# A change to a kernel

A Trainium2 kernel in raw Bass. Each change is traced through the code before it is run; then its result is given, and at the end why.

## The inputs

From the reference program:

~~~python
D_MODEL = 1024
BATCH = 1
SEQ = 256
DEPTH = 2
DEC_BATCH = 8
DEC_SEQ = 1
PAST_LEN = 1024
PAGE_SIZE = 128
N_EVEN = (DEPTH + 1) // 2
N_ODD = DEPTH // 2
MIX_WIDTH = D_MODEL
CONV_CH = MIX_WIDTH // 2
CONV_GROUPS = 8
CONV_W = 3
SGU_CH = MIX_WIDTH // 2
SGU_GROUPS = 4
SGU_GROUP_CH = SGU_CH // SGU_GROUPS
CHUNK = 128
N_HEADS = 16
HEAD_DIM = MIX_WIDTH // N_HEADS
N_KV_HEADS = 4
GROUP = N_HEADS // N_KV_HEADS
ROPE_DIM = HEAD_DIM // 4
ROPE_THETA = 500000.0
IDX_HEADS = 8
IDX_DIM = 64
IDX_ROPE_DIM = IDX_DIM // 4
TOPK_MAX = 256
Q_BLOCK = 64
D_FF = 256 * ((8 * D_MODEL // 3 + 255) // 256)
N_EXPERTS = 8
TOP_K = 2
D_EXPERT = D_MODEL
ALPHA = (2 * DEPTH) ** 0.25
BETA = (8 * DEPTH) ** -0.25
LN_EPS = 1e-5
EVEN_IN = 3 * CONV_CH + 2 * SGU_CH
EVEN_SPLITS = [CONV_CH, 2 * CONV_CH, 3 * CONV_CH, 3 * CONV_CH + SGU_CH]
Q_END = N_HEADS * HEAD_DIM
K_END = Q_END + N_KV_HEADS * HEAD_DIM
V_END = K_END + N_KV_HEADS * HEAD_DIM
QI_END = V_END + IDX_HEADS * IDX_DIM
~~~

The reference program's inputs, by name, type and shape:

~~~text
x_prompt: float32 [1, 256, 1024]
x_sample: float32 [8, 1, 1024]
cache_k: float32 [1, 80, 128, 4, 64]
cache_v: float32 [1, 80, 128, 4, 64]
cache_kidx: float32 [1, 80, 128, 64]
state_conv: float32 [1, 8, 2, 512]
page_table: int32 [8, 8]
ln1_g: float32 [2, 1024]
ln1_b: float32 [2, 1024]
ln2_g: float32 [2, 1024]
ln2_b: float32 [2, 1024]
w_in_even: float32 [1, 1024, 2560]
conv_w: float32 [1, 3, 512]
sgu_ln_g: float32 [1, 512]
sgu_ln_b: float32 [1, 512]
sgu_w: float32 [1, 4, 128, 128]
sgu_b: float32 [1, 4, 128]
w_out_even: float32 [1, 1024, 1024]
ffn_w1: float32 [1, 1024, 2816]
ffn_w3: float32 [1, 1024, 2816]
ffn_w2: float32 [1, 2816, 1024]
w_in_odd: float32 [1, 1024, 2120]
w_out_odd: float32 [1, 1024, 1024]
router_w: float32 [1, 1024, 8]
router_b: float32 [1, 8]
moe_w1: float32 [1, 8, 1024, 1024]
moe_w3: float32 [1, 8, 1024, 1024]
moe_w2: float32 [1, 8, 1024, 1024]
~~~

## The kernel

This version passes the check below. Parts that the changes do not touch are left out, as marked.

~~~python
from contextlib import ExitStack
import numpy as np
import concourse.bass as bass
from concourse import mybir
F32 = mybir.dt.float32
I32 = mybir.dt.int32
U32 = mybir.dt.uint32
ALU = mybir.AluOpType
ACT = mybir.ActivationFunctionType
AX = mybir.AxisListType.X
P = 128
D = 1024
KD = D // P
TP, TS = 256, 8
T = TP + TS
CH = 512
# ... lines 17 to 22 stand in the diff
RUN = 8
TOPK_P, TOPK_S = 64, 256
ALPHA = 4.0 ** 0.25
# ... lines 26 to 28 left out
NSLOT = 6
NB = 4
V_LN1G, V_LN1B, V_LN2G, V_LN2B, V_SG, V_SB, V_CW, NVEC = 0, 16, 32, 48, 64, 68, 72, 84
QI, KI, KK, VV, QQ = 0, 4, 5, 7, 9
ROPED = [QI, QI + 1, QI + 2, QI + 3, KI, KK, KK + 1] + [QQ + c for c in range(KD)]
class Count:
    def __init__(self, sem):
        self.sem, self.base, self.k, self.phase = sem, 0, 0, 0
    def inc(self, ins, by=1):
        ins.then_inc(self.sem, by)
        self.k += by
        return self.base + self.k
    def enter(self, i, per):
        self.start, self.per = self.base + self.k, per
        self.base, self.k, self.phase = self.start + i * per, 0, self.start
    def leave(self, n):
        assert self.k == self.per, (self.k, self.per)
        self.base, self.k = 0, self.start + n * self.per
        self.phase = 0
# ... lines 48 to 54 stand in the diff
        ctx.enter_context(nc.allow_non_contiguous_dma(reason="small tables and packed vectors"))
        def sb(name, shape, dt=F32):
            return ctx.enter_context(nc.sbuf_tensor(name, shape, dt))
        def sem(name):
            return ctx.enter_context(nc.semaphore(name))
        slot = [sb(f"slot{i}", [P, 4096]) for i in range(NSLOT)]
        xT = sb("xT", [P, KD, T])
        rT = sb("rT", [P, KD, T])
        sqT = sb("sqT", [P, KD, T])
# ... lines 64 to 72 stand in the diff
        one8 = sb("one8", [8, P])
        vecraw = sb("vecraw", [NVEC, P])
        vec = sb("vec", [P, NVEC])
# ... lines 76 to 78 left out
        silu = sb("silu", [P, 2, T])
        eps = sb("eps", [P, 1])
# ... lines 81 to 87 left out
        kvs = sb("kvs", [8, 512])
        kit = sb("kit", [P, 3, 64])
        wit = sb("wit", [P, 2, 8])
# ... lines 91 to 104 stand in the diff
        zext = scr[:, 0:4 * 258].rearrange("p (c t) -> p c t", c=4)
        vtok = scr[:, 1040:2064].rearrange("p (t c) -> p t c", t=2)
        wsT = scr[:, 3072:3584].rearrange("p (g i) -> p g i", g=4)
# ... lines 108 to 119 left out
        S = [scr[:, 2048 + 1024 * i:3072 + 1024 * i].rearrange("p (u h s) -> p u h s", u=2, h=2) for i in range(2)]
# ... lines 121 to 130 left out
        lgS = scr[:, 0:1152]
        SS = scr[:, 3072:3072 + 1032]
        bSS = scr[:, 4112:4112 + 1032]
# ... lines 134 to 142 stand in the diff
        slab_in = [sem(f"slab_in{s}") for s in range(NSLOT)]
        pool_consts, causal_w = sem("pool_consts"), sem("causal_w")
        group_done = sem("group_done")
# ... lines 146 to 152 stand in the diff
        z_done, z_t, z_copied = sem("z_done"), sem("z_t"), sem("z_copied")
        rot_done, roped = sem("rot_done"), sem("roped")
        tok_t, tok_copied = sem("tok_t"), sem("tok_copied")
        dots_done, rel_done, rel_used = sem("dots_done"), sem("rel_done"), sem("rel_used")
        sc_causal, bias_done, bias_causal = sem("sc_causal"), sem("bias_done"), sem("bias_causal")
        lg_done, lg_read, exp_done, prob_done = sem("lg_done"), sem("lg_read"), sem("exp_done"), sem("prob_done")
# ... lines 159 to 164 left out
        score_done, new_masked, row_t, row_done = sem("score_done"), sem("new_masked"), sem("row_t"), sem("row_done")
        row_masked, mask_wide, mask_copied = sem("row_masked"), sem("mask_wide"), sem("mask_copied")
        k_in = [sem(f"k_in{i}") for i in range(2)]
        v_in = [sem(f"v_in{i}") for i in range(2)]
        qbd_done, k_t, k_copied = sem("qbd_done"), sem("k_t"), sem("k_copied")
# ... lines 170 to 182 stand in the diff
        EIN_ORDER = (4, 1, 2, 3, 0)
        G_EIN = KD
        G_MIX = G_EIN + 20
        G_EOUT = G_MIX + 4
        G_UP = G_EOUT + KD
# ... lines 188 to 196 stand in the diff
            return v[:, 0], v[:, 1]
        @block.sync
        def _(sp):
            last = [None] * NSLOT
# ... lines 201 to 218 left out
            before = [last[s] for s in S_UP]
# ... lines 220 to 232 left out
            before = [last[s] for s in S_DOWN]
# ... lines 234 to 262 left out
            def load_expert(s, e):
                if s < 4:
                    for v, w in zip(up_views(s), (moe_w1[0], moe_w3[0])):
                        src = w[bass.ds(e, 1), :, 256 * s:256 * s + 256]
                        load(s, v, src.rearrange("e (k p) n -> p (e k) n", p=P))
                else:
                    src = moe_w2[0][bass.ds(e, 1), :, 512 * (s - 4):512 * (s - 4) + 512]
                    load(s, slab(s, KD, 512), src.rearrange("e (k p) n -> p (e k) n", p=P))
# ... lines 271 to 280 left out
            sp.dma_start(kv(v_p), ktv[:, :, 256:512]).then_inc(kv_stored, 16)
            sp.dma_start(ki_p[0, 0].rearrange("(t p) d -> p t d", p=P), kit[:, 0:2, :]).then_inc(kv_stored, 16)
            sp.dma_start(k_s[0, :, 0].rearrange("b h d -> b (h d)"), kvs[:, 0:256]).then_inc(kv_stored, 16)
            sp.dma_start(v_s[0, :, 0].rearrange("b h d -> b (h d)"), kvs[:, 256:512]).then_inc(kv_stored, 16)
            sp.dma_start(ki_s[0, :, 0], kit[0:8, 2, :]).then_inc(kv_stored, 16)
# ... lines 286 to 300 stand in the diff
        def _(pool):
            pool.memset(ones[:], 1.0 / D).then_inc(pool_consts, 1)
# ... lines 303 to 309 stand in the diff
                             (vecraw[16:32], ln1_b.rearrange("l (c p) -> (l c) p", p=P)),
                             (vecraw[32:48], ln2_g.rearrange("l (c p) -> (l c) p", p=P)),
                             (vecraw[48:64], ln2_b.rearrange("l (c p) -> (l c) p", p=P)),
# ... lines 313 to 332 left out
            pool.affine_select(out=wsr, in_=wsr, pattern=[[0, 4], [-1, P]], compare_op=ALU.is_ge, fill=0.0,
                               base=0, channel_multiplier=1).then_inc(causal_w, 1)
            pool.dma_start(conv_s[0, :, 0, :], str_[1:16:2, :]).then_inc(state_stored, 16)
            pool.wait_ge(idx_done, 1)
            kirows = cache_kidx[0].rearrange("n (r s) d -> (n r) (s d)", s=RUN)
            krows = cache_k[0].rearrange("n (r s) h d -> (n r) (s h d)", s=4)
# ... lines 339 to 348 stand in the diff
                pool.indirect_dma_start(out=dst, out_offset=None, in_=vrows,
                                        in_offset=off(0, b)).then_inc(v_in[b % 2], 16)
            for b in range(2):
                gather_ki(b)
            pool.wait_ge(x_ready, 4 + 2 * KD)
# ... lines 354 to 369 left out
            pool.affine_select(out=sc9, in_=sc9, pattern=[[-1, 8]], compare_op=ALU.is_equal, fill=NEG,
                               base=0, channel_multiplier=1).then_inc(new_masked, 1)
            for u in range(2, 2 * TS):
                pool.wait_ge(k_t, 2 * (u - 1))
                gather_k(u)
# ... lines 375 to 380 stand in the diff
            loads = [Count(s) for s in slab_in]
            got = [0]
            def arrived(s, by=16):
                loads[s].k += by
                pe.wait_ge(slab_in[s], loads[s].base + loads[s].k)
            def bank():
                g = done.base + done.k
                if done.phase + done.k >= NB:
                    pe.wait_ge(group_free, g - (NB - 1))
                return ps[(done.phase + done.k) % NB]
            def group(lhs, rhs, n, m=P):
                out = bank()[0:m, 0:T]
                for k in range(n):
                    mm = pe.matmul(out, lhs(k), rhs(k), start=(k == 0), stop=(k == n - 1))
                done.inc(mm)
            def stats(c, n, src, sq, ready):
                if c == 0 and got[0]:
                    pe.wait_ge(var_done, got[0])
                pe.wait_ge(*ready)
                squares[0] += 1
                pe.wait_ge(sq_done, squares[0])
                pe.matmul(ps[4][:, 0:T], ones[:], src[:, c, :], start=(c == 0), stop=(c == n - 1))
                mm = pe.matmul(ps[5][:, 0:T], ones[:], sq[:, c, :], start=(c == 0), stop=(c == n - 1))
                if c == n - 1:
                    mm.then_inc(stats_done, 1)
                    got[0] += 1
            squares = [0]
# ... lines 408 to 420 left out
            for c in range(KD):
                b = bank()
                for t in range(2):
                    pe.transpose(b[:, P * t:P * t + P], xtok[:, t, P * c:P * c + P], ident)
# ... lines 425 to 431 stand in the diff
            mm.then_inc(even_t, 1)
            for g in range(4):
                mm = pe.transpose(ps[7][:, P * g:P * g + P], wsr[:, g, :], ident)
            mm.then_inc(even_t, 1)
            pe.wait_ge(group_free, KD)
# ... lines 437 to 466 left out
            def up(s, xin):
                arrived(s, 32)
                for j in range(2):
                    for v in up_views(s):
                        group(lambda k: v[:, k, P * j:P * j + P], xin, KD)
# ... lines 472 to 533 left out
            for u in range(4):
                t, c0 = u // 2, 2 * (u % 2)
                L = P * (t + 1)
# ... lines 537 to 544 left out
            def logits(u):
                t, c0 = u // 4, 2 * (u % 4)
                L = P * (t + 1)
# ... lines 548 to 672 left out
            pe.wait_ge(x_ready, 4 + 3 * KD)
            for t in range(3):
                m = P if t < 2 else 8
                out = ps[6][0:m, 8 * t:8 * t + 8]
                for k in range(KD):
# ... lines 678 to 719 stand in the diff
            def squares(n, src, ready):
                for c in range(n):
                    act.wait_ge(ready[0], ready[1] + c + 1)
                    act.activation(sqT[:, c, :], src[:, c, :], ACT.Square).then_inc(sq_done, 1)
            def norm(n, dst, src, g, b):
                norms[0] += 1
                act.wait_ge(var_done, norms[0])
                act.activation(rstd[:], var[:], ACT.Sqrt, bias=eps[:, 0:1]).then_inc(std_done, 1)
                for c in range(n):
                    cen[0] += 1
                    act.wait_ge(centred, cen[0])
                    act.activation(dst[:, c, :], src[:, c, :], ACT.Identity, scale=vec[:, g + c:g + c + 1],
                                   bias=vec[:, b + c:b + c + 1]).then_inc(x_ready, 1)
            def silus(n, g0, first):
                for m in range(n):
                    act.wait_ge(group_done, g0 + 2 * m + 1)
                    act.wait_ge(group_free, g0 + 2 * m - 2)
                    act.activation(silu[:, m % 2, :], ps[(first + 2 * m) % NB][:, 0:T], ACT.Silu).then_inc(silu_done, 1)
# ... lines 738 to 744 stand in the diff
            with act.Fori(0, 2) as i:
                silus(10, G_UP + 20 * i, G_UP % NB)
# ... lines 747 to 752 stand in the diff
            for u in range(4):
                L = P * (u // 2 + 1)
# ... lines 755 to 761 left out
            def exps(u):
                L = P * (u // 4 + 1)
                for half in range(2):
                    act.wait_ge(lg_read, 2 * u + half + 1)
                    for c in range(2):
                        col = 4 * (u % 2) + 2 * half + c
                        row_ = S[u % 2][:, half, c, 0:L]
                        ins = act.activation(row_, row_, ACT.Exp, bias=stat[:, col:col + 1],
# ... lines 770 to 814 left out
            for a in range(2):
                act.copy(PTs[:, 4 * a:4 * a + 4, :].rearrange("p r q -> p (r q)"), ps[a][:, :]).then_inc(spt_copied, 1)
            act.copy(PTs[0:8, 8, :], ps[6][0:8, 0:P]).then_inc(spt_copied, 1)
            squares(KD, rT, (group_free, G_OOUT))
# ... lines 819 to 830 stand in the diff
            chain = Count(dchain)
            free = Count(group_free)
            norms = [0]
            def mark(ins):
                return chain.inc(ins)
            def link(ins):
                dve.wait_ge(dchain, chain.inc(ins))
            def filled(ahead=0):
                dve.wait_ge(group_done, free.base + free.k + 1 + ahead)
                return ps[(free.phase + free.k + ahead) % NB]
# ... lines 841 to 844 left out
            def norm(n, src):
                norms[0] += 1
                scale = float(KD // n)
                dve.wait_ge(stats_done, norms[0])
                link(V.tensor_scalar(mean[:], ps[4][:, 0:T], scale, None, ALU.mult))
                link(V.tensor_tensor(var[:], mean[:], mean[:], ALU.mult))
                V.scalar_tensor_tensor(out=var[:], in0=ps[5][:, 0:T], scalar=scale, in1=var[:],
                                       op0=ALU.mult, op1=ALU.subtract).then_inc(var_done, 1)
                dve.wait_ge(std_done, norms[0])
                link(V.reciprocal(rstd[:], rstd[:]))
                at = [mark(V.tensor_tensor(src[:, 0, :], src[:, 0, :], mean[:], ALU.subtract))]
                for c in range(n):
                    if c + 1 < n:
# ... lines 858 to 863 stand in the diff
            V.tensor_copy(vec[:], ps[6][:, 0:NVEC])
            V.tensor_copy(stT, ps[6][:, 128:192].rearrange("p (c n) -> p c n", c=4)).then_inc(even_tc, 1)
# ... lines 866 to 901 left out
            for t in range(2):
                ins = V.tensor_copy(vtok[:, t, :], ps[6 + t][:, :])
# ... lines 904 to 920 left out
            def hidden(m, dst):
                filled(1)
                b = ps[(free.phase + free.k + 1) % NB]
                free.inc(V.tensor_tensor(dst, silu[:, m % 2, :], b[:, 0:T], ALU.mult), 2)
            silus = Count(silu_done)
# ... lines 926 to 934 left out
            for m in range(2):
                silus.k += 1
                dve.wait_ge(silu_done, silus.base + silus.k)
# ... lines 938 to 943 stand in the diff
                n = ROPED[q]
                dve.wait_ge(rot_done, q + 1)
                mark(V.tensor_tensor(mean[:], hT[:, n, :], rope[:, 0, :], ALU.mult))
                link(V.tensor_tensor(var[:], ps[4 + q % 2][:, 0:T], rope[:, 1, :], ALU.mult))
                V.tensor_tensor(hT[:, n, :], mean[:], var[:], ALU.add).then_inc(roped, 1)
# ... lines 949 to 973 left out
            for u in range(4):
                t, c0 = u // 2, 2 * (u % 2)
                L = P * (t + 1)
                for half in range(2):
                    v = 2 * u + half
                    dve.wait_ge(rel_done, v + 1)
                    for c in range(2):
                        wgt = wit[:, t, 2 * (c0 + c) + half:2 * (c0 + c) + half + 1]
                        src = rel[half][:, c, 0:L]
                        if u % 2 == 0 and half == 0 and c == 0:
                            ins = V.tensor_scalar(sc[:, t, 0:L], src, wgt, None, ALU.mult)
# ... lines 985 to 996 left out
            for t in range(2):
                L = P * (t + 1)
# ... lines 999 to 1002 left out
            def masked_logits(u):
                t = u // 4
                L = P * (t + 1)
# ... lines 1006 to 1018 left out
            def probs(u):
                L = P * (u // 4 + 1)
# ... lines 1021 to 1062 left out
            for a in range(2):
# ... lines 1064 to 1068 left out
                ins = V.tensor_reduce(out=score[:, a].rearrange("p r b -> p b r"),
# ... lines 1070 to 1094 left out
            dve.wait_ge(v_used, TS)
            for j in range(2):
                o = ps[4][:, 64 * j:64 * j + 64].rearrange("p (b x) -> p x b", b=8)
                V.tensor_copy(yT[lo, 4 * j:4 * j + 4, TP:T], o[lo, 0:4])
                ins = V.tensor_copy(yT[hi, 4 * j:4 * j + 4, TP:T], o[hi, 4:8])
# ... lines 1100 to 1163 stand in the diff
    rope = np.zeros((2, P, T), np.float32)
    rope[0] = 1.0
# ... lines 1166 to 1179 left out
def kernel(**inputs):
    import concourse.bacc as bacc
    from concourse.bass_utils import run_bass_kernel_spmd
    nc = bacc.Bacc("TRN2", target_bir_lowering=False, num_devices=1)
    arrays = {name: np.ascontiguousarray(inputs[name]) for name in INPUTS}
# ... lines 1185 to 1190 stand in the diff
    return tuple(got.results[0][f"out_{i}"] for i in range(len(OUTPUTS)))
~~~

## The check

Each version is built for the chip and then run in the instruction-level simulator with its race detector on. The run must end, and the outputs must be finite and agree with the reference within bounds. A version can fail by a data race, a semaphore race, a deadlock, NaN or inf, wrong values, a read of memory that it has not written, or a refusal by the build. The simulator fills memory that was never written with NaN and refuses most reads of bytes that still belong to an earlier tile.

## Change 1, to the kernel above

~~~diff
--- before.py
+++ after.py
@@ -17,6 +17,8 @@
 FF = 2816
 KF = FF // P
 NE = 8
+CAP = 112
+ROUNDS = -(-(TP + TS) // CAP)
 PAST, PAGE = 1024, 128
 NPOOL = 80
 NPG = PAST // PAGE
@@ -48,7 +50,7 @@
 def build(nc, x_prompt, x_sample, cache_k, cache_v, cache_kidx, state_conv, page_table,
           ln1_g, ln1_b, ln2_g, ln2_b, w_in_even, conv_w, sgu_ln_g, sgu_ln_b, sgu_w, sgu_b,
           w_out_even, ffn_w1, ffn_w3, ffn_w2, w_in_odd, w_out_odd, router_w, router_b,
-          moe_w1, moe_w3, moe_w2, c_square, c_rope, c_pick,
+          moe_w1, moe_w3, moe_w2, c_square, c_rope, c_pick, x_rows, r_rows,
           y_p, y_s, k_p, v_p, ki_p, conv_p, k_s, v_s, ki_s, conv_s, chunk_s):
     ctx = ExitStack()
     with ctx:
@@ -64,9 +66,10 @@
         hT = sb("hT", [P, KF, T])
         yT = sb("yT", [P, KD, T])
         scr = sb("scr", [P, 6144])
-        kbuf = [sb("kbuf", [P, 4 * 256]), hT[:, 17:21, :].rearrange("p c t -> p (c t)")[:, 0:1024]]
-        kibuf = [sb(f"kibuf{i}", [P, RUN * 64]) for i in range(2)]
-        square = sb("square", [P, 3, P])
+        cache = sb("cache", [P, 2048])
+        kbuf = [cache[:, 0:1024], hT[:, 17:21, :].rearrange("p c t -> p (c t)")[:, 0:1024]]
+        kibuf = [cache[:, 1024 + 512 * i:1536 + 512 * i] for i in range(2)]
+        square = sb("square", [P, 5, P])
         rope = sb("rope", [P, 2, T])
         pick = sb("pick", [8, P])
         ones = sb("ones", [P, P])
@@ -91,14 +94,32 @@
         wiT = sb("wiT", [8, T])
         stat = sb("stat", [P, 24])
         qiB = sb("qiB", [P, 8, 8])
-        rt = sb("rt", [P, 3, 48])
+        lgr = sb("lgr", [P, 3, 8])
+        top = sb("top", [P, 3, 8])
+        mxi = sb("mxi", [P, 3, 8], U32)
+        topi = sb("topi", [P, 3, 8])
+        gate = sb("gate", [P, 4, 3])
+        choice = sb("choice", [P, 3, 3, 8])
+        place = sb("place", [P, 3, 8])
+        tg = sb("tg", [P, 3, 8, 2])
+        rowk = sb("rowk", [P, 3, 2], I32)
+        tmp8 = sb("tmp8", [P, 3, 8])
+        tmp8b = sb("tmp8b", [P, 3, 8])
+        rowf = sb("rowf", [P, 2, 3])
+        cnt = sb("cnt", [P, 4])
+        npass = sb("npass", [1, 1], I32)
         iota8 = sb("iota8", [P, 8])
-        mxi = sb("mxi", [P, 8], U32)
+        iotac = sb("iotac", [P, ROUNDS * CAP])
+        tokg = sb("tokg", [P, ROUNDS * NE + 1, 2])
+        curi = sb("curi", [P, 1], I32)
+        curg = sb("curg", [P, 2])
+        fin = sb("fin", [P, 3, 16])
         mx8p = sb("mx8p", [P, 8])
-        one_cell = sb("one_cell", [1, 2])
         ident = square[:, 0, :]
         rot = square[:, 1, :]
         swap = square[:, 2, :]
+        before = square[:, 3, :]
+        all1 = square[:, 4, :]
         ps = [ctx.enter_context(nc.psum_tensor(f"ps{i}", [P, 512], F32)) for i in range(8)]
         xtok = scr[:, 0:2048].rearrange("p (t d) -> p t d", t=2)
         xstok = scr[0:8, 2048:3072]
@@ -134,9 +155,15 @@
         PTs = scr[:, 0:1152].rearrange("p (r q) -> p r q", r=9)
         st8 = scr[:, 5152:5168]
         mx8 = scr[0:8, 5168:5176]
-        combT = wiT
-        yacc = hT[:, KD:2 * KD, :]
-        ytile = hT[:, 0:12, 0:256]
+        flat = lambda a: a[:].rearrange("p c t -> p (c t)")
+        xrow = flat(hT)[:, 0:3072].rearrange("p (t d) -> p t d", t=3)
+        hg = flat(hT)[:, 3072:3072 + KD * CAP].rearrange("p (c s) -> p c s", c=KD)
+        xgT = flat(hT)[:, 4000:4000 + KD * CAP].rearrange("p (c s) -> p c s", c=KD)
+        xg = flat(rT)[0:CAP, 0:D]
+        orow = flat(yT)[0:CAP, 0:D]
+        sel = scr[:, 0:3 * NE * CAP].rearrange("p (t e s) -> p t e s", t=3, e=NE)
+        res = scr[:, :].rearrange("p (t k d) -> p t k d", t=3, k=2)
+        silug = silu[:].rearrange("p a t -> p (a t)")[:, 0:2 * CAP].rearrange("p (a s) -> p a s", a=2)
         def slab(s, k, n):
             return slot[s][:, 0:k * n].rearrange("p (k n) -> p k n", k=k)
         consts_in, x_in, even_in, idx_in = sem("consts_in"), sem("x_in"), sem("even_in"), sem("idx_in")
@@ -146,7 +173,7 @@
         group_free = sem("group_free")
         silu_done = sem("silu_done")
         even_t, even_tc = sem("even_t"), sem("even_tc")
-        resid_done, sq_done = sem("resid_done"), sem("sq_done")
+        sq_done = sem("sq_done")
         stats_done, var_done, std_done = sem("stats_done"), sem("var_done"), sem("std_done")
         centred, x_ready = sem("centred"), sem("x_ready")
         vt_done, vt_copied = sem("vt_done"), sem("vt_copied")
@@ -170,13 +197,18 @@
         slg_done, slg_copied, slg_t = sem("slg_done"), sem("slg_copied"), sem("slg_t")
         smax_done, sexp_done, sprob_done = sem("smax_done"), sem("sexp_done"), sem("sprob_done")
         spt_done, spt_copied, v_used, so_done = sem("spt_done"), sem("spt_copied"), sem("v_used"), sem("so_done")
-        route_in, route_done, gate_e, comb_done, comb_t, combT_done, comb_wide, comb_ready = (
-            sem("route_in"), sem("route_done"), sem("gate_e"), sem("comb_done"), sem("comb_t"),
-            sem("combT_done"), sem("comb_wide"), sem("comb_ready"))
-        yt_done, yt_copied = sem("yt_done"), sem("yt_copied")
+        route_in, route_done, gate_e = sem("route_in"), sem("route_done"), sem("gate_e")
+        xt_t, xt_copied, rows_stored = sem("xt_t"), sem("xt_copied"), sem("rows_stored")
+        gathers_due = sem("gathers_due")
+        chosen, counted, passes_ready = sem("chosen"), sem("counted"), sem("passes_ready")
+        sel_ready, sel_done, cur_ready = sem("sel_ready"), sem("sel_done"), sem("cur_ready")
+        xg_in, rowk_ready, gb_in = sem("xg_in"), sem("rowk_ready"), sem("gb_in")
+        res_in = [sem(f"res_in{t}") for t in range(3)]
+        zeros_ready, rows_cleared = sem("zeros_ready"), sem("rows_cleared")
+        fvar, fstd, final_ready = sem("fvar"), sem("fstd"), sem("final_ready")
         even_stored, state_stored, kv_stored, y_stored = (
             sem("even_stored"), sem("state_stored"), sem("kv_stored"), sem("y_stored"))
-        dchain = sem("dchain")
+        dchain, tchain = sem("dchain"), sem("tchain")
         block = ctx.enter_context(nc.Block())
         S_EIN, S_EOUT, S_UP, S_UPLAST = (0, 1, 2, 3, 4), (5, 0), (1, 2, 3, 4, 5), 0
         S_DOWN, S_OIN, S_OOUT = (1, 2, 3, 4), (5, 0, 1, 2, 3), (4, 5)
@@ -188,9 +220,9 @@
         G_DOWN = G_UP + 2 * KF
         G_OIN = G_DOWN + KD
         G_OOUT = G_OIN + 18
-        G_COMB = G_OOUT + KD
-        G_MOE = G_COMB + NE
-        G_EXP = 3 * KD
+        G_XG = G_OOUT + KD
+        G_MOE = G_XG + 2
+        G_EXP = KD + 2 + 2
         kdim = "(k p) n -> p k n"
         def up_views(s):
             v = slot[s][:, :].rearrange("p (w k n) -> p w k n", w=2, k=KD)
@@ -286,15 +318,18 @@
             for s in (4, 5):
                 slot_free(s, None)
                 load_expert(s, 0)
-            with sp.Fori(1, NE) as e:
+            sp.wait_ge(passes_ready, 1)
+            n = sp.value_load(npass[0:1, 0:1], min_val=NE, max_val=ROUNDS * NE)
+            with sp.Fori(1, n) as i:
                 for s in range(NSLOT):
-                    sp.wait_ge(group_done, G_MOE + (e - 1) * G_EXP + 4 * (s + 1))
-                    load_expert(s, e)
+                    sp.wait_ge(group_done, G_MOE + (i - 1) * G_EXP + (2 * (s + 1) if s < 4 else KD + 2 + s - 3))
+                    load_expert(s, i % NE)
             for t in range(3):
-                sp.wait_ge(yt_copied, 2 * (t + 1))
-                m = P if t < 2 else 8
-                dst = y_p[0, P * t:P * t + P, :] if t < 2 else y_s[:, 0, :]
-                sp.dma_start(dst.rearrange("p (c q) -> p c q", q=256), ytile[0:m, 4 * t:4 * t + 4, :]).then_inc(y_stored, 16)
+                sp.wait_ge(final_ready, t + 1)
+                if t < 2:
+                    sp.dma_start(y_p[0, P * t:P * t + P, :], res[:, t, 0, :]).then_inc(y_stored, 16)
+                else:
+                    sp.dma_start(y_s[:, 0, :], res[0:8, t, 0, :]).then_inc(y_stored, 16)
             for stored, n in ((even_stored, 3), (state_stored, 1), (kv_stored, 6), (y_stored, 3)):
                 sp.wait_ge(stored, 16 * n)
         @block.gpsimd
@@ -303,7 +338,11 @@
             pool.memset(one8[:], 1.0).then_inc(pool_consts, 1)
             pool.iota(iota8[:], pattern=[[1, 8]], base=0, channel_multiplier=0,
                       allow_small_or_imprecise_dtypes=True).then_inc(pool_consts, 1)
-            pool.memset(one_cell[:], 0.0).then_inc(pool_consts, 1)
+            pool.iota(iotac[:], pattern=[[1, ROUNDS * CAP]], base=1, channel_multiplier=0,
+                      allow_small_or_imprecise_dtypes=True).then_inc(pool_consts, 1)
+            for t in range(3):
+                pool.iota(tg[:, t, :, 0], pattern=[[0, 8]], base=P * t, channel_multiplier=1,
+                          allow_small_or_imprecise_dtypes=True).then_inc(pool_consts, 1)
             pool.memset(eps[:], EPS).then_inc(pool_consts, 1)
             n = 0
             for dst, src in ((vecraw[0:16], ln1_g.rearrange("l (c p) -> (l c) p", p=P)),
@@ -339,10 +378,10 @@
             vrows = cache_v[0].rearrange("n (r s) h d -> (n r) (s h d)", s=RUN)
             off = lambda a, b: bass.IndirectOffsetOnAxis(ap=idx[:, a, b:b + 1].bitcast(U32), axis=0)
             def gather_ki(b):
-                pool.indirect_dma_start(out=kibuf[b % 2][:], out_offset=None, in_=kirows,
+                pool.indirect_dma_start(out=kibuf[b % 2], out_offset=None, in_=kirows,
                                         in_offset=off(0, b)).then_inc(ki_in[b % 2], 16)
             def gather_k(u):
-                pool.indirect_dma_start(out=kbuf[u % 2][:], out_offset=None, in_=krows,
+                pool.indirect_dma_start(out=kbuf[u % 2], out_offset=None, in_=krows,
                                         in_offset=off(1 + u % 2, u // 2)).then_inc(k_in[u % 2], 16)
             def gather_v(b):
                 dst = (rT, sqT)[b % 2][:].rearrange("p c t -> p (c t)")[:, 0:RUN * 256]
@@ -375,6 +414,38 @@
             for b in range(2, TS):
                 pool.wait_ge(v_used, b - 1)
                 gather_v(b)
+            for a, v in enumerate((ln2_g, ln2_b)):
+                pool.dma_start(cache[:, D * a:D * a + D], v[1:2, :].to_broadcast([P, D])).then_inc(gb_in, 16)
+            pool.wait_ge(xt_copied, 6)
+            pool.dma_start(x_rows[0:TP, :].rearrange("(t p) d -> p t d", p=P), xrow[:, 0:2, :]).then_inc(rows_stored, 16)
+            pool.dma_start(x_rows[TP:T, :], xrow[0:8, 2, :]).then_inc(rows_stored, 16)
+            def gather_x(now, places):
+                pool.wait_ge(cur_ready, now)
+                pool.sem_inc(gathers_due, 1)
+                if places:
+                    pool.wait_ge(sel_done, places)
+                pool.indirect_dma_start(out=xg, out_offset=None, in_=x_rows,
+                                        in_offset=bass.IndirectOffsetOnAxis(ap=curi[0:CAP, 0:1].bitcast(U32), axis=0)
+                                        ).then_inc(xg_in, 16)
+            pool.wait_ge(rows_cleared, 16)
+            pool.wait_ge(rows_stored, 32)
+            gather_x(1, 0)
+            pool.wait_ge(passes_ready, 1)
+            n = pool.value_load(npass[0:1, 0:1], min_val=NE, max_val=ROUNDS * NE)
+            with pool.Fori(0, n) as i:
+                pool.wait_ge(group_done, G_MOE + (i - 1) * G_EXP + KD + 2)
+                gather_x(i + 2, ROUNDS)
+                pool.wait_ge(group_free, G_MOE + (i + 1) * G_EXP)
+                pool.dma_start(r_rows[bass.ds(i * CAP, CAP), :], orow).then_inc(rows_stored, 16)
+            pool.wait_ge(rows_stored, 32 + 16 * n)
+            pool.sem_inc(gathers_due, 1)
+            pool.wait_ge(rowk_ready, 1)
+            for t in range(3):
+                m = P if t < 2 else 8
+                for k in range(2):
+                    pool.indirect_dma_start(out=res[0:m, t, k, :], out_offset=None, in_=r_rows,
+                                            in_offset=bass.IndirectOffsetOnAxis(
+                                                ap=rowk[0:m, t, k:k + 1].bitcast(U32), axis=0)).then_inc(res_in[t], 16)
         @block.tensor
         def _(pe):
             done = Count(group_done)
@@ -425,7 +496,7 @@
                 done.inc(pe.transpose(b[:, TP:T], xstok[:, P * c:P * c + P], square[0:8, 0, 0:8]))
             pe.wait_ge(even_in, 16 * 12)
             pe.wait_ge(causal_w, 1)
-            pe.wait_ge(pool_consts, 5)
+            pe.wait_ge(pool_consts, 8)
             pe.transpose(ps[6][:, 0:NVEC], vecraw[:], square[0:NVEC, 0, 0:NVEC])
             for c in range(4):
                 mm = pe.transpose(ps[6][:, 128 + 16 * c:144 + 16 * c], str_[:, P * c:P * c + P], square[0:16, 0, 0:16])
@@ -678,42 +749,74 @@
                     pe.matmul(out, xT[:, k, P * t:P * t + m], wrt[:, k, :], start=(k == 0), stop=False)
                 mm = pe.matmul(out, one8[0:1, 0:m], wrb[:], start=False, stop=True)
                 mm.then_inc(route_done, 1)
-            pe.wait_ge(comb_done, 3)
-            for t in range(3):
-                m = P if t < 2 else 8
-                mm = pe.transpose(ps[7][0:8, P * t:P * t + m], rt[0:m, t, 40:48], square[0:m, 0, 0:m])
-            mm.then_inc(comb_t, 1)
-            pe.wait_ge(combT_done, 1)
-            for e in range(NE):
-                b = bank()
-                done.inc(pe.matmul(b[:, 0:T], square[0:8, 0, e:e + 1].to_broadcast([8, P]), combT[:],
-                                   start=True, stop=True))
-            with pe.Fori(0, NE) as e:
-                done.enter(e, G_EXP)
-                for s in range(NSLOT):
-                    loads[s].enter(e, 32 if s < 4 else 16)
-                    if s < 4:
-                        up(s, x)
-                    else:
-                        if s == 4:
-                            pe.wait_ge(group_free, G_MOE + e * G_EXP + 2 * KD)
-                        arrived(s)
-                        for j in range(4):
-                            group(lambda k: slab(s, KD, 512)[:, k, P * j:P * j + P], lambda k: hT[:, k, :], KD)
-                    loads[s].leave(NE)
-                done.leave(NE)
-            for c in range(KD):
-                stats(c, KD, rT, sqT, (resid_done, c + 1))
-            pe.wait_ge(x_ready, 4 + 4 * KD)
             for t in range(3):
                 m = P if t < 2 else 8
                 for a in range(2):
-                    n = 2 * t + a
-                    if n >= 2:
-                        pe.wait_ge(yt_copied, n - 1)
+                    q = 2 * t + a
+                    if q >= 2:
+                        pe.wait_ge(xt_copied, q - 1)
+                    else:
+                        pe.wait_ge(var_done, got[0])
                     for c in range(4):
-                        mm = pe.transpose(ps[6 + n % 2][0:m, P * c:P * c + P], xT[:, 4 * a + c, P * t:P * t + m], ident)
-                    mm.then_inc(yt_done, 1)
+                        mm = pe.transpose(ps[4 + q % 2][0:m, P * c:P * c + P], xT[:, 4 * a + c, P * t:P * t + m], ident)
+                    mm.then_inc(xt_t, 1)
+            pe.wait_ge(chosen, 1)
+            for t in range(4):
+                m = 8 if t == 2 else P
+                out = ps[7][0:m, 8 * t:8 * t + 8]
+                last = min(t, 2)
+                for k in range(last + 1):
+                    mk = P if k < 2 else 8
+                    w = before if k == t else all1
+                    mm = pe.matmul(out, w[0:mk, 0:m], choice[0:mk, 2, k, :], start=(k == 0), stop=(k == last))
+            mm.then_inc(counted, 1)
+            for r in range(ROUNDS):
+                for e in range(NE):
+                    out = ps[(6, 7, 6)[r]][0:CAP, 2 * e:2 * e + 2]
+                    for t in range(3):
+                        m = P if t < 2 else 8
+                        if e == 0:
+                            pe.wait_ge(sel_ready, 3 * r + t + 1)
+                        mm = pe.matmul(out, sel[0:m, t, e, :], tg[0:m, t, e, :], start=(t == 0), stop=(t == 2))
+                mm.then_inc(sel_done, 1)
+            def gathered():
+                for a in range(2):
+                    b = bank()
+                    for c in range(4):
+                        mm = pe.transpose(b[:, CAP * c:CAP * c + CAP], xg[:, P * (4 * a + c):P * (4 * a + c) + P],
+                                          square[0:CAP, 0, 0:CAP])
+                    done.inc(mm)
+            pe.wait_ge(xg_in, 16)
+            gathered()
+            pe.wait_ge(passes_ready, 1)
+            n = pe.value_load(npass[0:1, 0:1], min_val=NE, max_val=ROUNDS * NE)
+            with pe.Fori(0, n) as i:
+                done.enter(i, G_EXP)
+                for s in range(NSLOT):
+                    loads[s].enter(i, 32 if s < 4 else 16)
+                pe.wait_ge(group_free, done.base)
+                for s in range(4):
+                    arrived(s, 32)
+                    for j in range(2):
+                        b = bank()
+                        for a, v in enumerate(up_views(s)):
+                            for k in range(KD):
+                                mm = pe.matmul(b[:, CAP * a:CAP * a + CAP], v[:, k, P * j:P * j + P], xgT[:, k, :],
+                                               start=(k == 0), stop=(k == KD - 1))
+                        done.inc(mm)
+                pe.wait_ge(xg_in, 16 * (i + 2))
+                gathered()
+                pe.wait_ge(group_free, done.base + KD)
+                for s in (4, 5):
+                    arrived(s)
+                    b = bank()
+                    for k in range(KD):
+                        mm = pe.matmul(b[0:CAP, :], hg[:, k, :], slab(s, KD, 512)[:, k, :],
+                                       start=(k == 0), stop=(k == KD - 1))
+                    done.inc(mm)
+                for s in range(NSLOT):
+                    loads[s].leave(n)
+                done.leave(n)
         @block.scalar
         def _(act):
             norms, cen = [0], [0]
@@ -738,7 +841,7 @@
             vT = hT[:, 16:20, :]
             squares(4, vT, (group_free, G_EIN))
             act.wait_ge(even_tc, 2)
-            act.wait_ge(pool_consts, 5)
+            act.wait_ge(pool_consts, 8)
             norm(4, vT, vT, V_SG, V_SB)
             squares(KD, rT, (group_free, G_EOUT))
             norm(KD, xT, rT, V_LN1G, V_LN1B)
@@ -747,6 +850,11 @@
             silus(2, G_UP + 40, G_UP % NB)
             squares(KD, rT, (group_free, G_DOWN))
             norm(KD, xT, rT, V_LN2G, V_LN2B)
+            act.wait_ge(zeros_ready, 1)
+            act.dma_start(r_rows[NE * CAP:ROUNDS * NE * CAP, :].rearrange("(p a) (c q) -> p (a c) q", p=P, q=512),
+                          silu[:].rearrange("p a t -> p (a t)")[:, 0:512].unsqueeze(1)
+                          .to_broadcast([P, (ROUNDS - 1) * NE * CAP * 2 // P, 512])
+                          ).then_inc(rows_cleared, 16)
             act.wait_ge(tok_t, 1)
             act.copy(ktv[:, 0, :], ps[4][:, :]).then_inc(tok_copied, 1)
             act.copy(kvs[:], ps[6][0:8, :]).then_inc(tok_copied, 1)
@@ -819,12 +927,23 @@
             norm(KD, xT, rT, V_LN1G + 8, V_LN1B + 8)
             for t in range(3):
                 m = P if t < 2 else 8
-                act.wait_ge(route_in, t + 1)
-                act.activation(rt[0:m, t, 25:26], rt[0:m, t, 24:25], ACT.Exp).then_inc(gate_e, 1)
-            with act.Fori(0, NE) as e:
-                silus(KD, G_MOE + e * G_EXP, G_MOE % NB)
-            squares(KD, rT, (resid_done, 0))
-            norm(KD, xT, rT, V_LN2G + 8, V_LN2B + 8)
+                for a in range(2):
+                    q = 2 * t + a
+                    act.wait_ge(xt_t, q + 1)
+                    act.copy(xrow[0:m, t, 512 * a:512 * a + 512], ps[4 + q % 2][0:m, :]).then_inc(xt_copied, 1)
+                    if q == 1:
+                        act.wait_ge(route_in, 1)
+                        act.activation(gate[:, 1, :], gate[:, 0, :], ACT.Exp).then_inc(gate_e, 1)
+            act.wait_ge(passes_ready, 1)
+            act.wait_ge(rows_cleared, 16)
+            n = act.value_load(npass[0:1, 0:1], min_val=NE, max_val=ROUNDS * NE)
+            with act.Fori(0, n) as i:
+                for m in range(KD):
+                    act.wait_ge(group_done, G_MOE + i * G_EXP + m + 1)
+                    act.wait_ge(group_free, G_MOE + i * G_EXP + m - 1)
+                    act.activation(silug[:, m % 2, :], ps[(G_MOE + m) % NB][:, 0:CAP], ACT.Silu).then_inc(silu_done, 1)
+            act.wait_ge(fvar, 1)
+            act.activation(fin[:, :, 14], fin[:, :, 13], ACT.Sqrt, bias=eps[:, 0:1]).then_inc(fstd, 1)
         @block.vector
         def _(dve):
             V = nc.vector
@@ -858,6 +977,10 @@
                         at.append(mark(V.tensor_tensor(src[:, c + 1, :], src[:, c + 1, :], mean[:], ALU.subtract)))
                     dve.wait_ge(dchain, at[c])
                     V.tensor_tensor(src[:, c, :], src[:, c, :], rstd[:], ALU.mult).then_inc(centred, 1)
+            V.memset(lgr[:], 0.0)
+            V.memset(place[:], 0.0)
+            V.memset(fin[:], 1.0)
+            V.memset(tokg[:, ROUNDS * NE, :], 0.0)
             for c in range(KD):
                 free.inc(V.tensor_copy(xT[:, c, :], filled()[:, 0:T]))
             dve.wait_ge(even_t, 1)
@@ -938,6 +1061,7 @@
                 hidden(m, hT[:, 20 + m, :])
             residual(KD)
             norm(KD, rT)
+            V.memset(silu[:], 0.0).then_inc(zeros_ready, 1)
             ropes = [0]
             def turn():
                 q = ropes[0]
@@ -1100,64 +1224,133 @@
             ins.then_inc(so_done, 1)
             residual(KD)
             norm(KD, rT)
+            dve.wait_ge(route_done, 3)
+            V.tensor_copy(lgr[:, 0:2, :], ps[6][:, 0:16].rearrange("p (t e) -> p t e", t=2))
+            link(V.tensor_copy(lgr[0:8, 2, :], ps[6][0:8, 16:24]))
             for t in range(3):
-                m = P if t < 2 else 8
-                r = rt[0:m, t, :]
-                dve.wait_ge(route_done, 3)
-                link(V.tensor_copy(r[:, 0:8], ps[6][0:m, 8 * t:8 * t + 8]))
-                link(V.max(out=r[:, 8:16], in_=r[:, 0:8]))
-                V.tensor_tensor(r[:, 24:25], r[:, 9:10], r[:, 8:9], ALU.subtract).then_inc(route_in, 1)
-                link(V.max_index(mxi[0:m, :], r[:, 8:16], r[:, 0:8]))
-                link(V.tensor_copy(r[:, 16:24], mxi[0:m, :]))
-                dve.wait_ge(gate_e, t + 1)
-                link(V.tensor_scalar(r[:, 26:27], r[:, 25:26], 1.0, None, ALU.add))
-                link(V.reciprocal(r[:, 27:28], r[:, 26:27]))
-                link(V.tensor_tensor(r[:, 28:29], r[:, 27:28], r[:, 25:26], ALU.mult))
-                mark(V.tensor_scalar(r[:, 32:40], iota8[0:m, :], r[:, 16:17], r[:, 27:28], ALU.is_equal, ALU.mult))
-                link(V.tensor_scalar(r[:, 40:48], iota8[0:m, :], r[:, 17:18], r[:, 28:29], ALU.is_equal, ALU.mult))
-                V.tensor_tensor(r[:, 40:48], r[:, 40:48], r[:, 32:40], ALU.add).then_inc(comb_done, 1)
-            dve.wait_ge(comb_t, 1)
-            V.tensor_copy(combT[:], ps[7][0:8, 0:T]).then_inc(combT_done, 1)
-            for e in range(NE):
-                free.inc(V.tensor_copy(yT[:, e, :], filled()[:, 0:T]))
-            link(V.memset(yacc, 0.0))
+                mark(V.max(out=top[:, t, :], in_=lgr[:, t, :]))
+            dve.wait_ge(dchain, chain.k)
+            V.tensor_tensor(gate[:, 0, :], top[:, :, 1], top[:, :, 0], ALU.subtract).then_inc(route_in, 1)
+            for t in range(3):
+                mark(V.max_index(mxi[:, t, :], top[:, t, :], lgr[:, t, :]))
+            dve.wait_ge(dchain, chain.k)
+            link(V.tensor_copy(topi[:], mxi[:]))
+            wide = lambda a: a.unsqueeze(2).to_broadcast([P, 3, 8])
+            io = iota8[:].unsqueeze(1).to_broadcast([P, 3, 8])
+            for k in range(2):
+                mark(V.tensor_tensor(choice[:, k], io, wide(topi[:, :, k]), ALU.is_equal))
+            dve.wait_ge(dchain, chain.k)
+            V.tensor_tensor(choice[:, 2], choice[:, 0], choice[:, 1], ALU.add).then_inc(chosen, 1)
+            dve.wait_ge(gate_e, 1)
+            link(V.tensor_scalar(gate[:, 2, :], gate[:, 1, :], 1.0, None, ALU.add))
+            link(V.reciprocal(gate[:, 2, :], gate[:, 2, :]))
+            link(V.tensor_tensor(gate[:, 3, :], gate[:, 2, :], gate[:, 1, :], ALU.mult))
+            mark(V.tensor_tensor(tmp8[:], choice[:, 0], wide(gate[:, 2, :]), ALU.mult))
+            link(V.tensor_tensor(tmp8b[:], choice[:, 1], wide(gate[:, 3, :]), ALU.mult))
+            mark(V.tensor_tensor(tg[:, :, :, 1], tmp8[:], tmp8b[:], ALU.add))
+            dve.wait_ge(counted, 1)
+            mark(V.scalar_tensor_tensor(out=place[:, 0:2, :], in0=ps[7][:, 0:16].rearrange("p (t e) -> p t e", t=2),
+                                        scalar=1.0, in1=choice[:, 2, 0:2, :], op0=ALU.add, op1=ALU.mult))
+            mark(V.scalar_tensor_tensor(out=place[0:8, 2, :], in0=ps[7][0:8, 16:24],
+                                        scalar=1.0, in1=choice[0:8, 2, 2, :], op0=ALU.add, op1=ALU.mult))
+            link(V.reduce_max(cnt[:, 0:1], ps[7][:, 24:32], AX))
+            def sel_round(r):
+                if r:
+                    dve.wait_ge(sel_done, r)
+                for t in range(3):
+                    m = P if t < 2 else 8
+                    V.tensor_tensor(sel[0:m, t], iotac[0:m, CAP * r:CAP * r + CAP].unsqueeze(1).to_broadcast([m, NE, CAP]),
+                                    place[0:m, t, :].unsqueeze(2).to_broadcast([m, NE, CAP]),
+                                    ALU.is_equal).then_inc(sel_ready, 1)
+            def places(r):
+                dve.wait_ge(sel_done, r + 1)
+                link(V.tensor_copy(tokg[0:CAP, NE * r:NE * r + NE, :],
+                                   ps[(6, 7, 6)[r]][0:CAP, 0:2 * NE].rearrange("p (e a) -> p e a", a=2)))
+            def current(i):
+                V.tensor_copy(curi[0:CAP, :], tokg[0:CAP, bass.ds(i, 1), 0]).then_inc(cur_ready, 1)
+            sel_round(0)
+            mark(V.tensor_scalar(cnt[:, 1:2], cnt[:, 0:1], float(CAP), float(NE), ALU.is_gt, ALU.mult))
+            link(V.tensor_scalar(cnt[:, 2:3], cnt[:, 0:1], 2.0 * CAP, float(NE), ALU.is_gt, ALU.mult))
+            link(V.scalar_tensor_tensor(out=cnt[:, 3:4], in0=cnt[:, 1:2], scalar=float(NE), in1=cnt[:, 2:3],
+                                        op0=ALU.add, op1=ALU.add))
+            V.tensor_copy(npass[:], cnt[0:1, 3:4]).then_inc(passes_ready, 1)
+            places(0)
+            current(0)
+            sel_round(1)
+            places(1)
+            sel_round(2)
+            places(2)
+            over = float(NE * CAP - CAP)
+            mark(V.tensor_scalar(tmp8[:], place[:], CAP + 1.0, over, ALU.is_ge, ALU.mult))
+            link(V.tensor_scalar(tmp8b[:], place[:], 2.0 * CAP + 1.0, over, ALU.is_ge, ALU.mult))
+            link(V.tensor_tensor(tmp8[:], tmp8[:], tmp8b[:], ALU.add))
+            link(V.scalar_tensor_tensor(out=tmp8[:], in0=place[:], scalar=-1.0, in1=tmp8[:], op0=ALU.add, op1=ALU.add))
+            link(V.scalar_tensor_tensor(out=tmp8[:], in0=io, scalar=float(CAP), in1=tmp8[:], op0=ALU.mult, op1=ALU.add))
+            for k in range(2):
+                link(V.tensor_tensor(tmp8b[:], tmp8[:], choice[:, k], ALU.mult))
+                link(V.tensor_reduce(out=rowf[:, k, :], in_=tmp8b[:], axis=AX, op=ALU.add))
+                ins = V.tensor_copy(rowk[:, :, k], rowf[:, k, :])
+            ins.then_inc(rowk_ready, 1)
+            def gathered():
+                for a in range(2):
+                    free.inc(V.tensor_copy(xgT[:, 4 * a:4 * a + 4, :],
+                                           filled()[:, 0:4 * CAP].rearrange("p (c s) -> p c s", c=4)))
+            gathered()
             dve.wait_ge(group_free, free.k)
-            with dve.Fori(0, NE) as e:
-                free.enter(e, G_EXP)
-                silus.enter(e, KD)
-                chain.enter(e, KD + 1)
+            n = dve.value_load(npass[0:1, 0:1], min_val=NE, max_val=ROUNDS * NE)
+            with dve.Fori(0, n) as i:
+                free.enter(i, G_EXP)
+                silus.enter(i, KD)
+                chain.enter(i, 1)
+                link(V.tensor_copy(curg[0:CAP, :], tokg[0:CAP, bass.ds(i, 1), :].rearrange("p a b -> p (a b)")))
+                current(i + 1)
                 for m in range(KD):
                     silus.k += 1
                     dve.wait_ge(silu_done, silus.base + silus.k)
-                    s_ = silu[:, m % 2, :]
-                    link(V.tensor_tensor(s_, s_, yT[:, bass.ds(e, 1), :].rearrange("p a t -> p (a t)"), ALU.mult))
-                    hidden(m, hT[:, m, :])
-                for c in range(KD):
-                    free.inc(V.tensor_tensor(yacc[:, c, :], yacc[:, c, :], filled()[:, 0:T], ALU.add))
+                    free.inc(V.tensor_tensor(hg[:, m, :], silug[:, m % 2, :],
+                                             filled()[:, CAP:2 * CAP], ALU.mult))
+                gathered()
+                dve.wait_ge(rows_stored, 32 + 16 * i)
+                for a in range(2):
+                    b = filled()
+                    free.inc(V.tensor_scalar(orow[:, 512 * a:512 * a + 512], b[0:CAP, :], curg[0:CAP, 1:2], None,
+                                             ALU.mult))
                 dve.wait_ge(group_free, free.base + free.k)
-                link(V.memset(one_cell[:], 0.0))
-                chain.leave(NE)
-                silus.leave(NE)
-                free.leave(NE)
-            for c in range(KD):
-                V.scalar_tensor_tensor(out=rT[:, c, :], in0=xT[:, c, :], scalar=ALPHA, in1=yacc[:, c, :],
-                                       op0=ALU.mult, op1=ALU.add).then_inc(resid_done, 1)
-            norm(KD, rT)
+                chain.leave(n)
+                silus.leave(n)
+                free.leave(n)
+            tail = Count(tchain)
+            then = lambda ins: dve.wait_ge(tchain, tail.inc(ins))
+            dve.wait_ge(gb_in, 32)
             for t in range(3):
                 m = P if t < 2 else 8
-                for a in range(2):
-                    n = 2 * t + a
-                    dve.wait_ge(yt_done, n + 1)
-                    V.tensor_copy(ytile[0:m, 4 * t + 2 * a:4 * t + 2 * a + 2, :],
-                                  ps[6 + n % 2][0:m, :].rearrange("p (c q) -> p c q", c=2)).then_inc(yt_copied, 1)
+                a, b = res[0:m, t, 0, :], res[0:m, t, 1, :]
+                dve.wait_ge(res_in[t], 32)
+                then(V.scalar_tensor_tensor(out=a, in0=xrow[0:m, t, :], scalar=ALPHA, in1=a, op0=ALU.mult, op1=ALU.add))
+                then(V.tensor_tensor(a, a, b, ALU.add))
+                for h in range(2):
+                    ins = V.bn_stats(fin[0:m, t, 6 * h:6 * h + 6], a[:, 512 * h:512 * h + 512])
+                then(ins)
+                ins = V.bn_aggr(fin[0:m, t, 12:14], fin[0:m, t, 0:12])
+            ins.then_inc(fvar, 1)
+            dve.wait_ge(fstd, 1)
+            then(V.reciprocal(fin[:, :, 15], fin[:, :, 14]))
+            for t in range(3):
+                m = P if t < 2 else 8
+                a = res[0:m, t, 0, :]
+                then(V.tensor_scalar(a, a, fin[0:m, t, 12:13], fin[0:m, t, 15:16], ALU.subtract, ALU.mult))
+                then(V.tensor_tensor(a, a, cache[0:m, 0:D], ALU.mult))
+                V.tensor_tensor(a, a, cache[0:m, D:2 * D], ALU.add).then_inc(final_ready, 1)
 def constants():
-    square = np.zeros((3, P, P), np.float32)
+    square = np.zeros((5, P, P), np.float32)
     square[0] = np.eye(P)
     for h in (0, 64):
         for i in range(8):
             square[1, h + i + 8, h + i] = -1.0
             square[1, h + i, h + i + 8] = 1.0
     square[2] = np.roll(np.eye(P), 64, axis=0)
+    square[3] = np.triu(np.ones((P, P)), 1)
+    square[4] = 1.0
     inv = np.float32(500000.0) ** (-np.arange(8, dtype=np.float32) / np.float32(8))
     pos = np.concatenate([np.arange(TP), np.full(TS, PAST)]).astype(np.float32)
     ang = (pos[:, None] * inv[None, :].astype(np.float32)).astype(np.float32)
@@ -1185,6 +1378,9 @@
     arrays.update(constants())
     args = [nc.dram_tensor(name, a.shape, mybir.dt.from_np(a.dtype), kind="ExternalInput").ap()
             for name, a in arrays.items()]
+    scratch = [nc.dram_tensor(name, shape, F32, kind="Internal").ap()
+               for name, shape in (("x_rows", (T, D)), ("r_rows", (ROUNDS * NE * CAP, D)))]
+    args += scratch
     args += [nc.dram_tensor(f"out_{i}", shape, F32, kind="ExternalOutput").ap() for i, shape in enumerate(OUTPUTS)]
     build(nc, *args)
     got = run_bass_kernel_spmd(nc, [arrays], core_ids=[0])
~~~

### Trace

1. The diff, hunk by hunk:
   - Constants: `CAP`=112, `ROUNDS`=ceil(264/112)=3.
   - `build` gains DRAM `x_rows` and `r_rows`.
   - `kbuf[0]` and both `kibuf` become parts of `cache` [P,2048]; `square` grows to 5.
   - Routing tiles replace `rt` and `one_cell`; `before` and `all1` are views of `square`.
   - `xrow`, `hg`, `xgT` lie in `hT`; `xg` in `rT`; `orow` in `yT`; `sel` and `res` in `scr`; `silug` in `silu`.
   - Semaphores: nine removed, about twenty added.
   - `G_XG`, `G_MOE`, `G_EXP`=8+2+2=12.
   - SP: expert loop over `n` passes, new stores.
   - Pool: iotas, ln2 rows, x rows, gathers, `r_rows` stores, result gathers.
   - PE: transposes of x, counts, selection, expert loop.
   - ACT: `pool_consts` 8, zero DMA, x copies, gate exp, silu loop, final sqrt.
   - DVE: memsets, routing, passes, final norm. Host: two constants, scratch tensors.

2. Does `pool_consts` still add up? The increments are ones, one8, iota8, iotac, three `tg` iotas and eps, which is 8. PE and ACT wait for 8. DVE reads `iota8` and `iotac` only after `dve.wait_ge(route_done, 3)`, which PE posts after its own wait, so those bytes are written.

3. Does an alias overlap a live neighbour? Flat `hT` has 22*264=5808 columns: `xrow` 0..3071, `hg` 3072..3967, `xgT` 4000..4895. `sel` is 3*8*112=2688 and `res` 6144 of `scr`'s 6144. `kibuf` occupies 1024..1535 and 1536..2047 of `cache`. The ln2 rows overwrite `cache` after the last `v_used` wait in `gather_v`. The PE code using `kbuf` and `kibuf` is left out; printed lines give only the `k_t` throttle for `kbuf`. No conflict is visible.

4. Does SBUF grow much? `cache` replaces 4096+2*2048 bytes with 8192, no change. `square` adds 1024, `iotac` 1344, and the small tiles under 2 KiB, less `rt`'s 576. Growth is below 4 KiB per partition; the full total cannot be formed because declarations are left out. It remains a small unknown.

5. x transposes: PE has waited `x_ready` for routing. For q=0,1 it waits `var_done`, so DVE has finished with ps[4] and ps[5]; for q≥2, `xt_copied >= q-1`. At q=5 the value 4 means copy q=3 has left ps[5]. ACT waits `route_in` only after q=1's copy, and DVE posts it from routing alone, so there is no cycle.

6. Counts: for t=0..2, `before` (strict upper triangle) counts earlier tokens in the same tile and `all1` earlier tiles; t=3 gives totals. In t=2, mk=8 and m=8. The four groups in ps[7] are consecutive; the Trainium skill's PSUM page says a starting matmul clears bank bits, not data, so completed columns stay. `place` is count plus one, times choice; unselected tokens hold 0 and `iotac` starts at 1, so they match no slot.

7. Selection rounds: `sel_ready` reaches 3, 6, 9. Round 2 reuses ps[6]: PE waits for 7, posted by DVE after `places(0)` and `places(1)`, whose copies are waited through `link`. `sel` is rewritten only after `sel_done >= r`. PE needs 9 before `xg_in`, and DVE reaches 9 without PE's gather, so no deadlock. An empty slot yields token 0, gate 0.

8. Pass count: `cnt[3] = cnt1 + 8 + cnt2`, hence 8, 16 or 24. The largest count, 264, is below 336. SP, Pool, PE and ACT wait `passes_ready`. DVE does not: is its own `value_load` safe? It comes after `link` waits on DVE instructions behind the `npass` copy, and VectorE's queue is strict FIFO according to the Trainium skill's PSUM page; those completions lie after the write. Closed.

9. Counters per pass: `done` 8+2+2=12; `free` 8+2+2; `silus` 8; `chain` 1; loads 32 or 16. `leave` asserts all match. 12 is a multiple of NB=4, so `phase` keeps the banks fixed, and ACT's `(G_MOE + m) % NB` agrees with PE.

10. `xg` and `curi`. First trip: Pool waits `group_done >= G_MOE-2`, reached before the initial transposes of `xg`. Does gather 2 overwrite it early? `cur_ready >= 2` comes from `current(1)` in DVE's loop, after DVE's `gathered()` waited both groups, so the transposes are finished. Middle trip i=5: the wait is `G_MOE + 4*12 + 10`, after pass 4's transposes. `curi` is rewritten after pass i-1's transposes, which needed that gather's `xg_in`. Last trip i=n-1: `current(n)` uses `tokg` index at most 24, which the memset fills; gather n+1 meets PE's `16*(n+1)`.

11. Expert data: `xgT` is rewritten after groups 9 and 10, behind all up groups; PE waits `group_free >= done.base` before reading it next. `hg` waits through the end-of-pass `group_free`. ACT waits `base+m-1`, so slot m%2 of `silug` is free; for m=0 the previous pass's m=6 is long consumed. DVE waits `silu_done` before reading the same bank, so ACT and DVE do not collide there. SP reloads slot 3 at +8, slot 4 at +11, slot 5 at +12, each behind its final reader.

12. `orow`: DVE waits `32 + 16*i`, exactly when store i-1 is complete; Pool stores after `group_free` reaches G_MOE+(i+1)*12. Only one such store is outstanding, and `gather_x(1, 0)` is preceded by the full 32 of the x stores. The partial-count hazard of sharing a DMA semaphore does not arise. `gathers_due` has no waiter, so its increments satisfy nothing.

13. Zero DMA: destination 1792 rows become [128,28,512], source 2*8*112*2/128=28 repeats. `zeros_ready` precedes it, and ACT waits `rows_cleared` before writing `silug`. Pool waits it before any `r_rows` store.

14. Result row: `place-1 + r*(896-112) + 112*e` equals (8r+e)*112+s, matching store row i*112. Pool waits `32+16*n`, `rowk_ready` and, inside the loop, `sel_done` 3 before writing `res` over `sel`. Each `res_in[t]` gets 32 from two gathers.

15. Final norm: each dependent write is waited through `tchain`. `bn_stats` takes 512 columns; `fin` was filled with 1.0, so sqrt on unused rows of t=2 reads initialised finite data. `fvar`, `fstd` and `final_ready` chain to SP. Operands are in SBUF on partitions from 0, legal for VectorE.

16. Weighing: no printed line leads to a fault. The riskiest new access is the gather into `xg` at trip 0, where the Pool threshold alone is too low; `pool.wait_ge(cur_ready, now)` closes it through DVE's `gathered()`. What remains is SBUF space and builder acceptance of register expressions such as `i % NE`. The forecast is that the version passes.

Verdict before the run: it passes the check (chance of passing: 76 in 100).

### Result

The version passed the check.

## Why change 1 passed

A near version failed with a data race:

~~~text
RaceCondition: Single-core race (core 0)
WRITE(curg) without proper synchronization with prior op READ(curg) which is DVE instruction #587, but this WRITE is only synchronized with DVE instructions through #583.
Prior Instruction I-4899 : DVE TensorScalarPtr wait:S[group_done]>=R[DVE_tmp_4896] out=[dt.float32@yT_set+512:[[2112, 112], [1, 512]]] in=[dt.float32@ps3_set:[[512, 112], [1, 512]], dt.float32@curg_set+1:[[2, 112], [1, 1]]] op0=AluOpType.mult reverse0=False op1=AluOpType.bypass reverse1=False apply_transpose=False is_tensor_scalar_addr=False is_scalar_tensor_tensor=False is_tensor_tensor_scan=False negate_second_output=False  update:S[group_free]++1
[cut]
~~~

From that version to this one (the hunks that bear on the fault; 6 others are left out):

~~~diff
--- before.py
+++ after.py
@@ -1302,7 +1316,10 @@
                     free.inc(V.tensor_scalar(orow[:, 512 * a:512 * a + 512], b[0:CAP, :], curg[0:CAP, 1:2], None,
                                              ALU.mult))
+                dve.wait_ge(group_free, free.base + free.k)
                 chain.leave(n)
                 silus.leave(n)
                 free.leave(n)
+            tail = Count(tchain)
+            then = lambda ins: dve.wait_ge(tchain, tail.inc(ins))
             dve.wait_ge(gb_in, 32)
             for t in range(3):
~~~

The easiest place to break was the single `curg` tile, rewritten at the top of each DVE pass and read at the bottom of the pass before. The top writes it with `link(V.tensor_copy(curg[0:CAP, :], ...))`. The bottom reads `curg[0:CAP, 1:2]` in the two `V.tensor_scalar(orow[...])` instructions, each posting `group_free`. The passing version follows them with `dve.wait_ge(group_free, free.base + free.k)`. At that point `free.k` is 12 (8 + 2 + 2), so both readers have completed before the next copy of `curg`.

The near version lacks that line. Its message names the pair: WRITE(curg) against READ(curg), DVE #587, a TensorScalarPtr from `ps3` into `yT` posting `group_free`. The write was synchronized only through #583.

The deciding rule comes from the message: program order on DVE did not count as ordering this write after that read; a wait on the read's completion was needed. The Trainium skill calls VectorE a strict FIFO with a drain between ops, so harm on a chip from this write after read is not run and unclear. The near diff changes other places too (the printed hunk also adds `tail` and `then` over `tchain`, and six hunks are left out); the visible message names only `curg`.

The trace in hindsight. The passing forecast rested on the closed waits of steps 10, 12 and 14, but no step tested the rewrite of `curg`. Step 11 named the line that protects it, only for `hg`.

False details:
- Step 1, "nine removed": eight semaphores go (`resid_done`, five `comb` names, `yt_done`, `yt_copied`).
- Step 6, "In t=2, mk=8": `mk` is 128 for k=0 and 1, and 8 only for k=2.
- Step 15, "each dependent write is waited through `tchain`": the h=0 `bn_stats` posts nothing, `bn_aggr` uses `fvar`, and the last add uses `final_ready`.

Steps 3 and 4 rested partly on left-out lines. The pass settles for the build the doubts over space and `i % NE`.

To carry over. When a hardware loop rewrites a single-buffered tile at its top, check that a wait or an explicit drain shows the last readers at its bottom complete before the rewrite, even when reader and writer share the DVE queue.
